# A change to a kernel

A Trainium2 kernel in raw Bass. Each change is traced through the code before it is run; then its result is given, and at the end why.

## The inputs

From the reference program:

~~~python
D_MODEL = 1024
BATCH = 1
SEQ = 512
DEPTH = 2
DEC_BATCH = 8
DEC_SEQ = 1
PAST_LEN = 512
PAGE_SIZE = 128
N_EVEN = (DEPTH + 1) // 2
N_ODD = DEPTH // 2
RMS_EPS = 1e-6
NEG = -1e30
HEAD_DIM = 64
A_HEADS = 8
A_WIDTH = A_HEADS * HEAD_DIM
A_BRANCHES = ((128, 1), (512, 4), (2048, 16))
A_MAX_WINDOW = 2048
A_KEYS = 128
A_BLOCK = 128
POOL_WINDOWS = (2, 4, 8, 16)
POOL_GROUPS = 4
POOL_WIDTH = D_MODEL - A_WIDTH
POOL_GROUP_DIM = POOL_WIDTH // POOL_GROUPS
POOL_HIST = max(POOL_WINDOWS) - 1
EVEN_IN = 3 * A_WIDTH + POOL_WIDTH
EVEN_MIX = A_WIDTH + POOL_WIDTH
GDN_HEADS = 8
GDN_DK = 128
GDN_DV = 128
GDN_QK = GDN_HEADS * GDN_DK
GDN_VW = GDN_HEADS * GDN_DV
GDN_CONV_CH = 2 * GDN_QK + GDN_VW
CONV_WIDTH = 4
GDN_CHUNK = 64
ODD_IN = GDN_CONV_CH + GDN_VW + 2 * GDN_HEADS
FFN_HIDDEN = -(-8 * D_MODEL // (3 * 256)) * 256
kernel_name = 'hybrid_dilated_pool_gdn_decoder_step'
F32 = jnp.float32
~~~

The reference program's inputs, by name, type and shape:

~~~text
x_prompt: float32 [1, 512, 1024]
x_sample: float32 [8, 1, 1024]
state_a_k: float32 [1, 8, 512, 8, 64]
state_a_v: float32 [1, 8, 512, 8, 64]
state_pool: float32 [1, 8, 15, 512]
state_conv: float32 [1, 8, 3, 3072]
state_gdn: float32 [1, 8, 8, 128, 128]
norm_mix: float32 [2, 1024]
norm_ffn: float32 [2, 1024]
w_in_a: float32 [1, 1024, 2048]
w_out_a: float32 [1, 1024, 1024]
w_pool: float32 [1, 4, 128, 128]
pool_scale: float32 [1, 512]
w_in_c: float32 [1, 1024, 4112]
w_conv_c: float32 [1, 4, 3072]
a_log_c: float32 [1, 8]
dt_bias_c: float32 [1, 8]
norm_out_c: float32 [1, 128]
w_out_c: float32 [1, 1024, 1024]
w_ffn_gate: float32 [2, 1024, 2816]
w_ffn_up: float32 [2, 1024, 2816]
w_ffn_down: float32 [2, 2816, 1024]
norm_final: float32 [1024]
~~~

## The kernel

This version passes the check below. Parts that the changes do not touch are left out, as marked.

~~~python
import math
from contextlib import ExitStack
import concourse.bass as bass
import numpy as np
from concourse import mybir
F32 = mybir.dt.float32
F32R = mybir.dt.float32r
ALU = mybir.AluOpType
ACT = mybir.ActivationFunctionType
AX = mybir.AxisListType
P = 128
D_MODEL = 1024
SEQ = 512
NS = 8
T = SEQ + NS
TH = T // 2
KD = D_MODEL // P
HEADS = 8
HD = 64
A_W = HEADS * HD
PAST = 512
POOL_HIST = 15
POOL_WINDOWS = (2, 4, 8, 16)
QB = SEQ // P
# ... lines 25 to 27 left out
GH = 8
CONV = 4
QK = GH * P
SLOT = 2048
LEVELS = (1, 2, 4, 8, 16, 32, 64)
# ... lines 33 to 35 left out
KEYS_B = 96
# ... lines 37 to 40 left out
N_FFN = 2 * FT + KD * len(PARTS)
N_IN_C = N_FFN0 + N_FFN
# ... lines 43 to 47 left out
C_ID = 0
# ... lines 49 to 51 left out
G_LEVEL = 0
# ... lines 53 to 88 left out
def decode_table():
    dist = [PAST - t for t in range(PAST - KEYS_A, PAST)] + [PAST - 4 * r for r in range(KEYS_B)] + [0]
    rows = [[8.0 * (log_count(d) - slope(h) * d) for d in dist] for _ in range(NS) for h in range(HEADS)]
    return np.asarray(rows, np.float32)
def pool_table():
    rows = [[1.0 / min(t + 1, w) for t in range(SEQ)] + [1.0 / w] * NS for w in POOL_WINDOWS]
# ... lines 95 to 101 left out
        self.sem, self.names, self.n = sem, {x: n for n, x in enumerate(names)}, 0
        assert len(self.names) == len(names)
    def at(self, name, turn=0):
        return turn * len(self.names) + self.names[name] + 1
    def all(self, turn=1):
        return turn * len(self.names)
    def done(self, name, instruction):
        assert self.names[name] == self.n % len(self.names), (name, self.n)
        self.n += 1
        instruction.then_inc(self.sem, 1)
def build(nc, a, o):
    ctx = ExitStack()
    with ctx:
        def sem(name):
            return ctx.enter_context(nc.semaphore(name))
# ... lines 117 to 122 stand in the diff
        wconv = sb("wconv", [CONV, 3 * GH])
        rstd = sb("rstd", T)
        ssum = sb("ssum", T)
        sq = sb("sq", [2, T])
# ... lines 127 to 142 left out
        with ExitStack() as s:
# ... lines 144 to 163 left out
            with ExitStack() as s1:
# ... lines 165 to 169 left out
                pooled = sb("pooled", [2, T], F32, s1)
        with ExitStack() as s:
            gate_n = sb("gate_n", T, F32, s)
            gate_s = sb("gate_s", T, F32, s)
# ... lines 174 to 180 stand in the diff
            cprod = sb("cprod", [3 * GH, NS], F32, s)
            rows = sb("rows", T, F32, s)
            acol = sb("acol", 4, F32, s)
            tokcols = sb("tokcols", [QB, 64], F32, s)
# ... lines 185 to 194 left out
            with ExitStack() as s1:
                qn = sb("qn", T, F32, s1)
                kn = sb("kn", T, F32, s1)
                rowsel = sb("rowsel", T, F32, s1)
                gcb = sb("gcb", T, F32, s1)
                egb = sb("egb", T, F32, s1)
                betab = sb("betab", T, F32, s1)
# ... lines 202 to 208 stand in the diff
                    rqk = sb("rqk", [2, T], F32, s2)
                with ExitStack() as s2:
                    lev = sb("lev", [2, QB, P], F32, s2)
                    sb("unused", 2 * (T - SEQ), F32, s2)
                    tinv = sb("tinv", [QB, P], F32, s2)
                    tinvT = sb("tinvT", [QB, P], F32, s2)
                    sb("unused2", 2 * (T - SEQ), F32, s2)
                    qg = sb("qg", T, F32, s2)
                    kbg = sb("kbg", T, F32, s2)
                    attT = sb("attT", [QB, P], F32, s2)
                    vb = sb("vb", [QB, P], F32, s2)
                    kdec = sb("kdec", [QB, P], F32, s2)
                    t_all = sb("t_all", [QB, P], F32, s2)
                    kq = sb("kq", [NS, 2], F32, s2)
                    sm = sb("sm", [7, NS], F32, s2)
                    state = sb("state", P, F32, s2)
# ... lines 225 to 235 stand in the diff
        acc = ctx.enter_context(nc.psum_tensor("acc", [P, 4, 512], F32))
        aux = ctx.enter_context(nc.psum_tensor("aux", [P, 4, 512], F32))
        def halves(x):
# ... lines 239 to 244 stand in the diff
            return acc[:, 2 * slot:2 * slot + 2, 0:TH]
        def auxv(pair):
            return aux[:, 2 * pair:2 * pair + 2, 0:TH]
        def column(tensor, n):
            return tensor[:, n:n + 1] if isinstance(n, int) else tensor[:, bass.ds(n, 1)]
        ident = const[:, C_ID:C_ID + P]
# ... lines 251 to 330 left out
        at = {e: Steps(sem(f"mix_{e}"), n) for e, n in
              {"pe": pe_att, "dve": dve_att, "act": act_att, "pool": pool_att}.items()}
        pre = {e: Steps(sem(f"pre_{e}"), n) for e, n in {
            "pe": ["chist0", "chist1", "ab", "rows_turned"],
# ... lines 335 to 343 stand in the diff
            "act": ["tap_q", "tap_k", "silu_q", "silu_k", "silu_g"],
# ... lines 345 to 357 stand in the diff
            "pe": ["v0", "o0", "s0"] + [f"{x}{c}" for c in range(1, QB) for x in ("ks", "v", "o", "s")] + ["dx", "dqk", "dk_turned", "dv_turned", "osum", "outer"],
            "act": [f"v{c}" for c in range(QB)] + ["oT", "o_sq", "o_ln", "o_rs", "g_hi"],
            "dve": ["s0", "r1", "s1", "r2", "s2", "r3", "s3", "dv", "dqk", "do", "d_rows", "dvexp", "s_new", "on", "og", "g_lo"],
# ... lines 361 to 371 left out
        def _(sp):
# ... lines 373 to 386 left out
            sp.dma_start(o["conv_sample"][0, :, 0:CONV - 2, :], a["state_conv"][0, :, 1:CONV - 1, :]).then_inc(copied, 16)
            def cached(dst, src, b0, signal):
                cache = src[0, b0:b0 + 4].rearrange("b t h d -> t b (h d)")
                sp.dma_start(dst[:, :, 0, :], cache[PAST - KEYS_A:PAST]).then_inc(signal, 16)
                sp.dma_start(dst[0:KEYS_B, :, 1, :], cache[0:PAST - KEYS_A:4]).then_inc(signal, 16)
            def own_row(dst, r, b0, signal):
                for b in range(4):
                    sp.dma_start(dst[KEYS_B:KEYS_B + 1, b, 1, :], z_tok[b0 + b:b0 + b + 1, r, :]).then_inc(signal, 16)
# ... lines 395 to 429 left out
            def turn(it, ahead=None, a_on=True, b_on=True):
# ... lines 431 to 441 left out
                if a_on:
                    sp.wait_ge(a_dve.sem, a_dve.at("z_v", it - 1))
# ... lines 444 to 485 left out
        def _(pe):
# ... lines 487 to 501 left out
            def norm_sum(k):
# ... lines 503 to 505 left out
                mm.then_inc(ss_full, 1)
# ... lines 507 to 524 left out
            U.done("par", nc.tensor.transpose(aux[:, 3, 64:64 + 96], par_rows[0:96, 1], ident[0:96, 0:96]))
# ... lines 526 to 599 left out
            def turn_probs(h, b):
# ... lines 601 to 609 left out
                for k in range(b + 1):
                    tr = nc.tensor.transpose(aux[:, 2, k * P:(k + 1) * P], prob[:, h % 2, off + k * P:off + (k + 1) * P], ident)
                A.done(f"p_turned{h}{b}", tr)
            def weigh(h, b):
# ... lines 614 to 617 left out
                for k in range(b + 1):
                    mm = nc.tensor.matmul(aux[:, 3, b * HD:(b + 1) * HD], probT[:, b % 2, k * P:(k + 1) * P],
                                          v_tok[:, k, h * HD:(h + 1) * HD], start=k == 0, stop=k == b)
                A.done(f"pv{h}{b}", mm)
            def samples(h, b):
# ... lines 623 to 638 left out
                if (h, b) == (7, 0):
                    pe.wait_ge(dve_at.sem, dve_at.at("dec_pT"))
                    pe.wait_ge(cv_in, 96)
                    for sample in range(NS):
# ... lines 643 to 645 left out
                        for t in range(4):
                            c = (t * NS + sample) * 2
                            two = slice(sample * HEADS + 2 * t, sample * HEADS + 2 * t + 2)
                            nc.tensor.matmul(acc[:, 0, c:c + 2], vals[:, sample % 4, 0, t * P:(t + 1) * P], dec_pT[:, 0, two], start=True, stop=False)
                            mm = nc.tensor.matmul(acc[:, 0, c:c + 2], vals[0:KEYS_B + 1, sample % 4, 1, t * P:(t + 1) * P],
                                                  dec_pT[0:KEYS_B + 1, 1, two], start=False, stop=True)
                    A.done("dec_out", mm)
            for h in range(HEADS + 1):
# ... lines 654 to 661 left out
                if h:
                    weigh(h - 1, QB - 1)
                    if h % 2 == 0:
                        t = h // 2 - 1
                        pe.wait_ge(dve_at.sem, dve_at.at(f"o{h - 1}"))
                        for b in range(QB):
                            tr = nc.tensor.transpose(aux[:, 2, b * P:(b + 1) * P], o_tok[:, b], ident)
# ... lines 669 to 674 left out
            R = pre["pe"]
# ... lines 676 to 678 left out
            for half in range(2):
                for t in range(12):
                    tile = 12 * half + t
                    tr = nc.tensor.transpose(aux[:, half, t * 24:(t + 1) * 24], crow[0:24, tile * P:(tile + 1) * P], ident[0:24, 0:24])
                R.done(f"chist{half}", tr)
            pe.wait_ge(pre["dve"].sem, pre["dve"].at("wab_lo"))
            for w, x, part in ((wab_hi, h_hi, 0), (wab_hi, h_lo, 1), (wab_lo, h_hi, 2)):
                pe.wait_ge(h_hi_made, KD * 3)
                pe.wait_ge(h_lo_made, KD * 3)
                for k in range(KD):
                    for b in range(2):
# ... lines 690 to 700 stand in the diff
                    pe.wait_ge(acc_read, n - 1)
                    pe.wait_ge(w_hi_made, n + 1)
                if j == 4:
                    pe.wait_ge(w_lo_made, n + 1)
                w, x = ((w_hi, h_hi), (w_hi, h_lo), (w_lo, h_hi))[j // 2]
                for k in range(4 * (j % 2), 4 * (j % 2) + 4):
                    for b in range(2):
                        last = nc.tensor.matmul(acc[:, 2 * slot + b, 0:TH], w[:, slot, k * P:(k + 1) * P],
# ... lines 709 to 720 stand in the diff
                            wait(gg["dve"], "z_q" if j == 12 else "z_k", it)
                        product_sixth(N_IN_C + 4 * it + j // 6, j // 6 % 2, j % 6)
                def tail_rows(stage, h, name, n, zslot, slot):
                    pe.wait_ge(acc_read, n + 1)
                    stage.done(f"tail_{name}", nc.tensor.transpose(acc[0:11, 2 * slot, TH:TH + P], zc[:, zslot, SEQ:CONV - 1 + T], ident))
                def spread(name, lhs, rhs):
                    for b in range(2):
                        mm = nc.tensor.matmul(aux[:, b, 0:TH], lhs, rhs[:, b * TH:(b + 1) * TH], start=True, stop=True)
                    A.done(name, mm)
                def by_chunk(name, bank, lhs, rhs):
                    for c in range(QB):
                        mm = nc.tensor.matmul(aux[:, bank, c * P:(c + 1) * P], lhs(c), rhs(c), start=True, stop=True)
                    A.done(name, mm)
                def turned(name, bank, src):
                    for c in range(QB):
                        tr = nc.tensor.transpose(aux[:, bank, c * P:(c + 1) * P], src(c), ident)
# ... lines 737 to 757 stand in the diff
                        B.done(f"ks{c}", nc.tensor.matmul(aux[:, 2, 0:P], kbg[:, c * P:(c + 1) * P], state[:], start=True, stop=True))
                def chunk_v(c):
                    if b_on:
# ... lines 761 to 763 left out
                def chunk_o(c):
                    if b_on:
                        wait(gb["act"], f"v{c}", hb)
                        if c:
                            nc.tensor.matmul(aux[:, 3, c * P:(c + 1) * P], state[:], qg[:, c * P:(c + 1) * P], start=True, stop=False)
# ... lines 769 to 777 stand in the diff
                    if b_on:
                        wait(ga["dve"], "attT", hb)
                    spread("gc", delta[0:64, G_HALF + P:G_HALF + 2 * P], rowsel[0:64])
                if b_on:
# ... lines 782 to 785 left out
                if a_on:
                    wait(ga["act"], "egb", ha)
                    spread("beta", delta[0:64, G_HALF:G_HALF + P], rowsel[0:64])
                chunk_o(0)
                weights_product(3)
                if a_on:
                    wait(ga["act"], "sq_q", ha)
# ... lines 793 to 798 stand in the diff
                    spread("ss_k", ones, sqg[:, 1])
                chunk_v(1)
                weights_product(5)
# ... lines 802 to 805 left out
                if a_on:
                    wait(ga["dve"], "kn", ha)
# ... lines 808 to 814 left out
                if a_on:
                    wait(ga["dve"], "one", ha)
# ... lines 817 to 826 left out
                if b_on:
                    pe.wait_ge(s_read, 16 * hb + 16)
                    wait(gb["dve"], f"s{QB - 1}", hb)
                    for b in range(NS):
                        mm = nc.tensor.matmul(aux[:, 2, 2 * b:2 * b + 2], s_in[:, b], kq[:, b], start=True, stop=True)
# ... lines 832 to 845 left out
                if b_on:
                    wait(gb["act"], "o_sq", hb)
                    wait(gb["dve"], "d_rows", hb)
                    for b in range(2):
                        mm = nc.tensor.matmul(auxv(1)[:, b], ones, osq[:, b * TH:(b + 1) * TH], start=True, stop=True)
# ... lines 851 to 853 left out
                if b_on:
                    wait(gb["dve"], "dvexp", hb)
                    wait(gb["act"], "o_ln", hb)
                    for b in range(2):
                        mm = nc.tensor.matmul(aux[:, 2 + b], kv_rows[0:NS, 0], dvexp[0:NS, b], start=True, stop=True)
# ... lines 859 to 871 left out
                if a_on:
                    wait(ga["act"], "silu_v", ha)
# ... lines 874 to 894 left out
            for b in range(QB + 1):
                rows_b = P if b < QB else NS
                pe.wait_ge(fd.sem, fd.at(f"y{KD - 1}") if b < 2 else fd.at(f"y_tok{b - 2}"))
                for m in range(KD):
                    tr = nc.tensor.transpose(acc[0:rows_b, m // 4 + 2 * (b % 2), (m % 4) * P:(m % 4 + 1) * P], y_fin[:, m, b * P:b * P + rows_b], ident)
                Z.done(f"y{b}", tr)
        @block.scalar
        def _(act):
            def convert(n, slot, turn):
                act.wait_ge(w_loaded[slot], 16 * turn + 16)
                if not isinstance(n, int) or n >= 2:
                    act.wait_ge(acc_full, n - 1)
                nc.scalar.activation(w_hi[:, slot], w_raw[:, slot], ACT.Copy).then_inc(w_hi_made, 1)
            def gamma(k, m):
                return column(par, KD * NORM_ROWS[k] + m)
            def norm_tile(k, m, slot, x_sem, x_at):
# ... lines 911 to 914 left out
                if k < 4:
                    nc.scalar.activation(h_hi[:, m], xT[:, m], ACT.Copy, scale=gamma(k, m)).then_inc(h_hi_made, 1)
                nc.scalar.activation(sq[:, slot], xT[:, m], ACT.Square).then_inc(sq_made, 1)
            def norm_factor(k):
                nc.scalar.preload_act_table_set("natural_log_exp_and_others")
                act.wait_ge(ss_full, k + 1)
                nc.scalar.activation(halves(rstd), auxv(0), ACT.Ln, bias=eps_col, scale=1.0 / D_MODEL).then_inc(ln_made, 1)
                act.wait_ge(ln_made, k + 1)
                nc.scalar.activation(rstd[:], rstd[:], ACT.Exp, scale=-0.5).then_inc(rstd_made, 1)
            def ffn(k, base, g_base):
                norm_factor(k)
                nc.scalar.preload_act_table_set("silu_and_others")
                for part, kt in enumerate(PARTS):
                    with act.Fori(0, kt) as i:
# ... lines 929 to 935 left out
                        nc.scalar.activation(g_hi[:, i], gu[:], ACT.Copy).then_inc(g_hi_made, 1)
# ... lines 937 to 961 left out
            act.wait_ge(up["dve"].sem, up["dve"].at("par"))
# ... lines 963 to 1008 left out
            R = pre["act"]
            norm_factor(2)
# ... lines 1011 to 1016 stand in the diff
            R.done("exp_sp", nc.scalar.activation(abt[32:40, 1], abt[32:40, 1], ACT.Exp))
            act.wait_ge(R.sem, R.at("exp_sp"))
            R.done("ln_sp", nc.scalar.activation(abt[32:40, 1], abt[32:40, 1], ACT.Ln, bias=one_col[32:40]))
            R.done("exp_a", nc.scalar.activation(acol[32:40, 2:3], acol[32:40, 0:1], ACT.Exp))
            G, A, B = gg["act"], ga["act"], gb["act"]
            def turn(it, g_on, a_on, b_on):
                ha, hb = it - 1, it - 2
# ... lines 1024 to 1033 stand in the diff
                        if c:
                            wait(gb["pe"], f"s{c - 1}", hb)
                        B.done(f"v{c}", nc.scalar.activation(vnew[:], aux[:, 2, P:2 * P], ACT.Copy))
                def last_tap(stage, name, r, h, zslot, n):
                    act.wait_ge(acc_read, n + 1)
                    apart(act)
                    stage.done(f"tap_{name}", nc.scalar.activation(y[:, r], zc[:, zslot, CONV - 1:], ACT.Copy,
                                                                   scale=column(wconv[:, CONV - 1], r * GH + h)))
                def silu(stage, name, h, out):
# ... lines 1043 to 1055 stand in the diff
                v_new(0)
                if a_on:
                    wait(gg["act"], "silu_k", ha)
                    A.done("sq_q", nc.scalar.activation(sqg[:, 0], y[:, 0], ACT.Square))
# ... lines 1060 to 1069 left out
                    wait(ga["dve"], "edk", ha)
# ... lines 1071 to 1074 left out
                if g_on:
                    convert(n0 + 2, 0, N_IN_C // 2 + 2 * it + 1)
                    if a_on:
                        wait(ga["dve"], "qn", ha)
# ... lines 1079 to 1085 left out
                if g_on:
                    convert(n0 + 3, 1, N_IN_C // 2 + 2 * it + 1)
                    if a_on:
                        wait(ga["dve"], "kn", ha)
                    last_tap(G, "k", 1, it, 1, n0 + 1)
                to_t(2)
# ... lines 1092 to 1117 stand in the diff
                    wait(gb["dve"], "og", hb)
                    apart(act)
                    B.done("g_hi", nc.scalar.activation(g_hi[:, hb], yo[:], ACT.Copy))
                if g_on:
                    act.wait_ge(acc_read, n0 + 3)
# ... lines 1123 to 1138 left out
        def _(dve):
            def convert(n, slot):
                dve.wait_ge(w_hi_made, n + 1)
                nc.vector.tensor_tensor(w_lo[:, slot], w_raw[:, slot], w_hi[:, slot].bitcast(F32), ALU.subtract).then_inc(w_lo_made, 1)
            def norm_tile(k, m, x_sem=None, x_at=None):
# ... lines 1144 to 1146 left out
                nc.vector.scalar_tensor_tensor(h_lo[:, m], xT[:, m], column(par, KD * NORM_ROWS[k] + m), h_hi[:, m].bitcast(F32),
                                               ALU.mult, ALU.subtract).then_inc(h_lo_made, 1)
            def add_to_stream(n, m, slot):
                dve.wait_ge(acc_full, n + 1)
                nc.vector.tensor_tensor(halves(xT[:, m]), accv(slot), halves(xT[:, m]), ALU.add).then_inc(acc_read, 1)
            def scaled(out, n, slot):
                dve.wait_ge(acc_full, n + 1)
                nc.vector.tensor_tensor(halves(out), accv(slot), halves(rstd), ALU.mult).then_inc(acc_read, 1)
            def ffn(k, base, g_base):
                dve.wait_ge(rstd_made, k + 1)
                for part, kt in enumerate(PARTS):
                    with dve.Fori(0, kt) as i:
# ... lines 1159 to 1165 left out
                        nc.vector.tensor_tensor(gu[:], up_n[:], gate_s[:], ALU.mult).then_inc(gu_made, 1)
# ... lines 1167 to 1185 left out
            dve.wait_ge(upe.sem, upe.at("par"))
            U.done("par", nc.vector.tensor_copy(par[:, 0:45], aux[:, 3, 0:45]))
# ... lines 1188 to 1317 left out
            R, ppe, pact, ppool = pre["dve"], pre["pe"], pre["act"], pre["pool"]
            def own(steps, name, turn=0):
                dve.wait_ge(steps.sem, steps.at(name, turn))
            dve.wait_ge(rstd_made, 3)
            own(pact, "wab_hi")
            R.done("wab_lo", nc.vector.tensor_tensor(wab_lo[:], wab_pad[:], wab_hi[:].bitcast(F32), ALU.subtract))
            for half in range(2):
# ... lines 1325 to 1330 stand in the diff
                    own(R, "sum1")
                R.done(f"prod{i}", nc.vector.tensor_tensor(dst[:], chist[:, :, :, i], wconv[:, i].unsqueeze(2).to_broadcast([P, 3 * GH, NS]), ALU.mult))
                if i:
                    own(R, f"prod{i}")
# ... lines 1335 to 1353 left out
            R.done("cum", nc.vector.tensor_tensor_scan(rows[32:40], delta[32:40, G_KEEP:G_KEEP + T], abt[32:40, 0], 0.0, ALU.mult, ALU.add))
            own(ppe, "rows_turned")
            R.done("tokcols", nc.vector.tensor_copy(tokcols[:].rearrange("p c m -> p (c m)"), aux[:, 0, 0:256]))
            G, A, B = gg["dve"], ga["dve"], gb["dve"]
            identity = ident.unsqueeze(1).to_broadcast([P, QB, P])
            def turn(it, g_on, a_on, b_on):
                ha, hb = it - 1, it - 2
                n0 = N_IN_C + 4 * it
                def wait(steps, name, h):
                    dve.wait_ge(steps.sem, steps.at(name, h))
# ... lines 1364 to 1367 left out
                def conv(stage, name, r, h, zslot):
                    wait(ga["act"] if name == "v" else gg["act"], f"tap_{name}", h)
                    for i in range(CONV - 1):
                        stage.done(f"tap_{name}{i}", nc.vector.scalar_tensor_tensor(
                            y[:, r, 0:SEQ], zc[:, zslot, i:i + SEQ], column(wconv[:, i], r * GH + h), y[:, r, 0:SEQ], ALU.mult, ALU.add))
                        wait(stage, f"tap_{name}{i}", h)
                    stage.done(f"tap_{name}3", nc.vector.tensor_tensor(y[:, r, SEQ:T], y[:, r, SEQ:T], cprod[:, r * GH + h], ALU.add))
                def rows_out(stage, name, r, h, slot):
                    wait(ga["pe"] if name == "v" else gg["pe"], f"tail_{name}", h)
                    stage.done(f"z_{name}", nc.vector.tensor_copy(z_rows[0:11, r], acc[0:11, 2 * slot, TH:TH + P]))
# ... lines 1378 to 1388 stand in the diff
                    wait(gb["pe"], f"s{c}", hb)
                    if c == 0:
                        B.done("s0", nc.vector.tensor_copy(state[:], aux[:, 2, 2 * P:3 * P]))
                    else:
                        wait(B, f"s{c - 1}", hb)
                        B.done(f"s{c}", nc.vector.scalar_tensor_tensor(state[:], state[:], sm[:, 6, c:c + 1], aux[:, 2, 2 * P:3 * P], ALU.mult, ALU.add))
                def residue(c):
# ... lines 1396 to 1410 stand in the diff
                if a_on:
                    rows_out(A, "v", 2, ha, 1)
                    wait(ga["act"], "gcb", ha)
                    A.done("diff", nc.vector.tensor_tensor(decay[:], chunks(gcb), chunk_col(32), ALU.subtract))
                    A.done("edk", nc.vector.tensor_tensor(edk[:], chunks(gcb)[:, :, P - 1], tokcols[:, :, bass.ds(32 + ha, 1)].rearrange("p c m -> p (c m)"), ALU.subtract))
# ... lines 1416 to 1418 left out
                    A.done("qn", nc.vector.tensor_tensor(qn[:], y[:, 0], rqk[:, 0], ALU.mult))
                    wait(ga["act"], "rs_k", ha)
                    A.done("kn", nc.vector.tensor_tensor(kn[:], y[:, 1], rqk[:, 1], ALU.mult))
                residue(2)
                if a_on:
                    wait(ga["act"], "decay", ha)
                    A.done("bdecay", nc.vector.scalar_tensor_tensor(bdecay[:].rearrange("p c m -> p (c m)"), betab[:, 0:SEQ], -1.0,
# ... lines 1426 to 1458 stand in the diff
                    B.done("dv", nc.vector.tensor_tensor(sm[:, 2], sm[:, 1], sx[:, :, 0], ALU.subtract))
                    wait(B, "dv", hb)
# ... lines 1461 to 1472 stand in the diff
                    wait(B, "d_rows", hb)
# ... lines 1474 to 1494 stand in the diff
                    wait(ga["pe"], "turn_k", ha)
                    wait(ga["act"], "edk", ha)
                    A.done("kdec", nc.vector.tensor_tensor(kdec[:], blocks(aux[:, 3]), edk[:].unsqueeze(2).to_broadcast([P, QB, P]), ALU.mult))
                    A.done("dkq", nc.vector.tensor_tensor(sm[:, 0], qn[:, SEQ:T], kn[:, SEQ:T], ALU.mult))
                    wait(ga["act"], "silu_v", ha)
                    A.done("dvb", nc.vector.tensor_tensor(sm[:, 1], y[:, 2, SEQ:T], betab[:, SEQ:T], ALU.mult))
# ... lines 1501 to 1506 stand in the diff
                if a_on:
# ... lines 1508 to 1523 stand in the diff
            turn(GH, False, True, True)
            turn(GH + 1, False, False, True)
            with dve.Fori(0, KD // 2) as i:
# ... lines 1527 to 1541 left out
        def _(pool):
            def add_squares(k):
# ... lines 1544 to 1547 left out
                def add(i):
                    for s in range(2):
# ... lines 1550 to 1553 left out
                        nc.gpsimd.tensor_tensor(ssum[:], ssum[:], sq[:, s], ALU.add).then_inc(ss_added, 1)
# ... lines 1555 to 1568 left out
            for g in range(4):
                pool.wait_ge(acc_read, g + 1)
                src = zT[:, 12 + g]
                for n in range(g + 1):
                    dst, s = run[:, n % 2], 1 << n
# ... lines 1574 to 1596 left out
            R = pre["pool"]
# ... lines 1598 to 1601 left out
            pool.dma_start(delta[:], a["delta_table"]).then_inc(delta_in, 16)
# ... lines 1603 to 1607 left out
            pool.wait_ge(acc_read, N_IN_C)
# ... lines 1609 to 1611 left out
            pool.wait_ge(wab_in, 16)
            pool.wait_ge(R.sem, R.at("wab_zero"))
            R.done("wab_pad_b", nc.gpsimd.tensor_copy(wab_pad[:, :, 0:GH], wab_raw[:, :, 0:GH]))
# ... lines 1615 to 1620 stand in the diff
                def wait(steps, name, h):
                    pool.wait_ge(steps.sem, steps.at(name, h))
                def level(n):
                    if a_on:
                        mask = delta[:, G_LEVEL + n * P:G_LEVEL + (n + 1) * P].unsqueeze(1).to_broadcast([P, QB, P])
                        A.done(f"lev{n}", nc.gpsimd.tensor_tensor(lev[:, n % 2], lowT[:], mask, ALU.mult))
                if a_on:
                    if b_on:
                        wait(ga["pe"], "beta", hb)
                    A.done("rowsel", nc.gpsimd.tensor_tensor(rowsel[0:64], rows[0:64], delta[0:64, bass.ds(G_SEL + ha, 1)].to_broadcast([64, T]), ALU.mult))
# ... lines 1631 to 1638 stand in the diff
                    for n in (3, 4):
                        wait(ga["pe"], f"p{n - 2}", ha)
                        level(n)
# ... lines 1642 to 1681 left out
~~~

## The check

Each version is built for the chip and then run in the instruction-level simulator with its race detector on. The run must end, and the outputs must be finite and agree with the reference within bounds. A version can fail by a data race, a semaphore race, a deadlock, NaN or inf, wrong values, a read of memory that it has not written, or a refusal by the build. The simulator fills memory that was never written with NaN and refuses most reads of bytes that still belong to an earlier tile.

## Change 1, to the kernel above

~~~diff
--- before.py
+++ after.py
@@ -117,6 +117,7 @@
         def sb(name, cols, dt=F32, stack=ctx):
             shape = [P, *cols] if isinstance(cols, (list, tuple)) else [P, cols]
             return stack.enter_context(nc.sbuf_tensor(name, shape, dt))
+        NL = len(LEVELS)
         xT = sb("xT", [KD, T])
         const = sb("const", C_END)
         par = sb("par", 48)
@@ -174,7 +175,7 @@
             up_n = sb("up_n", T, F32, s)
             gu = sb("gu", T, F32, s)
         with ExitStack() as s:
-            zc = sb("zc", [2, CONV - 1 + T], F32, s)
+            zc = sb("zc", [3, CONV - 1 + T], F32, s)
             y = sb("y", [3, T], F32, s)
             delta = sb("delta", G_END, F32, s)
             chist = sb("chist", [3 * GH, NS, CONV - 1], F32, s)
@@ -202,7 +203,7 @@
                 decay = sb("decay", [QB, P], F32, s1)
                 bdecay = sb("bdecay", [QB, P], F32, s1)
                 lowT = sb("lowT", [QB, P], F32, s1)
-                ip = sb("ip", [QB, P], F32, s1)
+                ip = sb("ip", [NL - 1, QB, P], F32, s1)
                 edk = sb("edk", QB, F32, s1)
                 with ExitStack() as s2:
                     sqg = sb("sqg", [2, T], F32, s2)
@@ -225,11 +226,10 @@
                     resid = sb("resid", P, F32, s2)
                     vnew = sb("vnew", P, F32, s2)
                     yo = sb("yo", T, F32, s2)
-                    osq = sb("osq", T, F32, s2)
-                    ors = sb("ors", T, F32, s2)
                     s_in = sb("s_in", [NS, P], F32, s2)
                     dvexp = sb("dvexp", [2, SEQ], F32, s2)
                     kv_rows = sb("kv_rows", [2, P], F32, s2)
+        osq, ors = sq[:, 0], sq[:, 1]
         with ExitStack() as s:
             y_fin = sb("y_fin", [KD, T], F32, s)
             y_tok = sb("y_tok", [QB + 1, D_MODEL], F32, s)
@@ -239,6 +239,11 @@
             return x.rearrange("p (b t) -> p b t", b=2)
         def apart(engine):
             engine.nop()
+        def half_cols(x, n, second=False):
+            k = x.rearrange("p c (k two s) -> p (c k) two s", two=2, s=1 << n)
+            return k[:, :, 1 if second else 0, :]
+        def packed(bank, n):
+            return aux[:, bank, 0:SEQ // 2].rearrange("p (k s) -> p k s", s=1 << n)
         def blocks(x):
             return x.rearrange("p (c m) -> p c m", m=P)
         def accv(slot):
@@ -335,9 +340,8 @@
             "act": ["wab_hi", "exp_b", "exp_sp", "ln_sp", "exp_a"],
             "dve": ["wab_lo", "chist0", "chist1", "prod0", "prod1", "sum1", "prod2", "sum2", "ab",
                     "beta1", "beta", "dt", "abs", "sp", "nega", "g", "cum", "tokcols"],
-            "pool": ["zc", "wab_zero", "wab_pad_b", "wab_pad_a", "rows_zero"],
+            "pool": ["zc", "wab_zero", "wab_pad_b", "wab_pad_a", "rows_zero", "ip_ones"],
         }.items()}
-        NL = len(LEVELS)
         taps = lambda r: [f"tap_{r}{i}" for i in range(4)]
         gg = {e: Steps(sem(f"heads_g_{e}"), n) for e, n in {
             "pe": ["tail_q", "tail_k"],
@@ -345,13 +349,13 @@
             "dve": ["z_q"] + taps("q") + ["z_k"] + taps("k"),
         }.items()}
         ga = {e: Steps(sem(f"heads_a_{e}"), n) for e, n in {
-            "pe": ["tail_v", "gc", "beta", "ss_q", "ss_k", "kk", "t_turned", "p1", "t1", "u1", "p2", "t2", "u2", "p3", "t3", "u3",
-                   "p4", "t4", "u4", "p5", "t5", "u5", "turn_k", "p6", "turn_v", "u6", "qk"],
+            "pe": ["gc", "beta", "ss_q", "tail_v", "ss_k", "kk", "t_turned", "p1", "t1", "p2", "u1", "t2", "p3", "u2", "t3",
+                   "p4", "u3", "t4", "p5", "u4", "t5", "turn_k", "p6", "u5", "turn_v", "u6", "qk"],
             "act": ["tap_v", "gcb", "egb", "sq_q", "sq_k", "ln_q", "rs_q", "ln_k", "rs_k", "decay", "edk", "tinv",
-                    "t1", "t2", "t3", "t4", "kq_k", "kq_q", "silu_v", "t5"],
-            "dve": taps("v") + ["betab", "z_v", "diff", "edk", "qn", "kn", "bdecay", "low", "one", "ip1", "u1", "ip2", "u2",
-                                "qg", "kb", "kbg", "ip3", "u3", "ip4", "u4", "ip5", "u5", "kdec", "dkq", "dvb", "keep_k", "keep_e", "keep_c",
-                                "ip6", "vb", "u6", "attT"],
+                    "t1", "t2", "t3", "t4", "silu_v", "t5", "kq_k", "kq_q"],
+            "dve": ["betab", "z_v", "diff", "edk", "qn", "kn", "bdecay", "diag", "low", "one"] + taps("v") + ["ip1", "u1", "ip2", "u2",
+                                "ip3", "u3", "ip4", "qg", "kb", "kbg", "u4", "ip5", "kdec", "dkq", "dvb", "keep_k", "keep_e", "keep_c",
+                                "u5", "ip6", "vb", "t_first", "u6", "attT"],
             "pool": ["rowsel", "mask"] + [f"lev{n}" for n in range(NL)],
         }.items()}
         gb = {e: Steps(sem(f"heads_b_{e}"), n) for e, n in {
@@ -690,11 +694,6 @@
                         mm = nc.tensor.matmul(aux[0:64, 2 + b, 0:TH], w[:, k], x[:, k, b * TH:(b + 1) * TH],
                                               start=part == 0 and k == 0, stop=part == 2 and k == KD - 1)
             R.done("ab", mm)
-            pe.wait_ge(pre["dve"].sem, pre["dve"].at("cum"))
-            for c in range(QB):
-                tr = nc.tensor.transpose(aux[:, 0, c * 64:(c + 1) * 64], rows[0:64, c * P:(c + 1) * P], ident[0:64, 0:64])
-            R.done("rows_turned", tr)
-            pe.wait_ge(pre["dve"].sem, pre["dve"].at("tokcols"))
             G, A, B = gg["pe"], ga["pe"], gb["pe"]
             def product_sixth(n, slot, j):
                 if j == 0:
@@ -709,12 +708,19 @@
                                                 x[:, k, b * TH:(b + 1) * TH], start=j == 0 and k == 0, stop=j == 5 and k == KD - 1)
                 if j == 5:
                     last.then_inc(acc_full, 1)
+            for j in range(12):
+                product_sixth(N_IN_C + j // 6, j // 6, j % 6)
+            pe.wait_ge(pre["dve"].sem, pre["dve"].at("cum"))
+            for c in range(QB):
+                tr = nc.tensor.transpose(aux[:, 0, c * 64:(c + 1) * 64], rows[0:64, c * P:(c + 1) * P], ident[0:64, 0:64])
+            R.done("rows_turned", tr)
+            pe.wait_ge(pre["dve"].sem, pre["dve"].at("tokcols"))
             def turn(it, g_on, a_on, b_on):
                 ha, hb = it - 1, it - 2
                 def wait(steps, name, h):
                     pe.wait_ge(steps.sem, steps.at(name, h))
                 def weights_product(j):
-                    if g_on:
+                    if g_on and (a_on or j >= 12):
                         if j == 6 and a_on:
                             wait(ga["dve"], "z_v", ha)
                         if j in (12, 18):
@@ -737,21 +743,29 @@
                     A.done(name, tr)
                 def cols(x):
                     return lambda c: x[:, c * P:(c + 1) * P]
+                def by_half(name, bank, n, lhs, x, second=False):
+                    for c in range(QB):
+                        mm = nc.tensor.matmul(aux[:, bank, c * P // 2:(c + 1) * P // 2].rearrange("p (k s) -> p k s", s=1 << n), lhs(c),
+                                              half_cols(x[:, c:c + 1], n, second), start=True, stop=True)
+                    A.done(name, mm)
                 def level_p(n):
                     if not a_on:
                         return
                     wait(ga["act"], "tinv" if n == 1 else f"t{n - 1}", ha)
+                    wait(ga["pool"], f"lev{n}", ha)
+                    by_half(f"p{n}", 0, n, lambda c: lev[:, n % 2, c], tinv)
                     if n > 1:
-                        wait(ga["dve"], f"u{n - 1}", ha)
-                    wait(ga["pool"], f"lev{n}", ha)
-                    by_chunk(f"p{n}", 0, lambda c: lev[:, n % 2, c], lambda c: tinv[:, c])
+                        turned(f"u{n - 1}", 1, lambda c: tinv[:, c])
                 def level_t(n):
                     if not a_on:
                         return
                     wait(ga["dve"], f"ip{n}", ha)
+                    if n > 1:
+                        wait(ga["dve"], f"u{n - 1}", ha)
                     if n < NL - 1:
-                        by_chunk(f"t{n}", 1, lambda c: tinvT[:, c], lambda c: ip[:, c])
-                    by_chunk(f"u{n}", 0, lambda c: ip[:, c], lambda c: tinvT[:, c])
+                        by_half(f"t{n}", 1, n, lambda c: tinvT[:, c], ip[:, n - 1])
+                    else:
+                        by_half(f"u{n}", 0, n, lambda c: ip[:, n - 1, c], tinvT, True)
                 def chunk_k(c):
                     if b_on:
                         wait(gb["dve"], f"s{c - 1}", hb)
@@ -769,9 +783,6 @@
                         B.done(f"o{c}", nc.tensor.matmul(aux[:, 3, c * P:(c + 1) * P], vnew[:], attT[:, c], start=c == 0, stop=True))
                         B.done(f"s{c}", nc.tensor.matmul(aux[:, 2, 2 * P:3 * P], kdec[:, c], vnew[:], start=True, stop=True))
                 weights_product(0)
-                if a_on:
-                    wait(gg["dve"], "z_k", ha)
-                    tail_rows(A, ha, "v", N_IN_C + 4 * ha + 3, 0, 1)
                 weights_product(1)
                 if a_on:
                     wait(ga["pool"], "rowsel", ha)
@@ -793,6 +804,9 @@
                     wait(ga["dve"], "betab", ha)
                     spread("ss_q", ones, sqg[:, 0])
                 chunk_k(1)
+                if a_on:
+                    wait(gg["dve"], "z_k", ha)
+                    tail_rows(A, ha, "v", N_IN_C + 4 * ha + 3, 2, 1)
                 weights_product(4)
                 if a_on:
                     wait(ga["act"], "ln_q", ha)
@@ -1011,6 +1025,7 @@
             pre_dve = pre["dve"]
             act.wait_ge(pre["pool"].sem, pre["pool"].at("wab_pad_a"))
             R.done("wab_hi", nc.scalar.activation(wab_hi[:], wab_pad[:], ACT.Copy))
+            convert(N_IN_C + 1, 1, N_IN_C // 2)
             act.wait_ge(pre_dve.sem, pre_dve.at("ab"))
             R.done("exp_b", nc.scalar.activation(abt[0:8, 0], ab[0:8], ACT.Exp, scale=-1.0))
             act.wait_ge(pre_dve.sem, pre_dve.at("abs"))
@@ -1024,10 +1039,13 @@
                 n0 = N_IN_C + 4 * it
                 def wait(steps, name, h):
                     act.wait_ge(steps.sem, steps.at(name, h))
-                def to_t(n, dst="t"):
+                def to_t(n):
                     if a_on:
                         wait(ga["pe"], "t_turned" if n == 0 else f"t{n}", ha)
-                        A.done("tinv" if n == 0 else f"t{n}", nc.scalar.activation(tinv[:].rearrange("p c m -> p (c m)"), aux[:, 1], ACT.Copy))
+                        if n == 0:
+                            A.done("tinv", nc.scalar.activation(tinv[:].rearrange("p c m -> p (c m)"), aux[:, 1], ACT.Copy))
+                        else:
+                            A.done(f"t{n}", nc.scalar.activation(half_cols(tinv, n), packed(1, n), ACT.Copy))
                 def v_new(c):
                     if b_on:
                         wait(gb["pe"], f"v{c}", hb)
@@ -1043,13 +1061,13 @@
                     wait(ga["dve"] if name == "v" else gg["dve"], f"tap_{name}3", h)
                     stage.done(f"silu_{name}", nc.scalar.activation(out, out, ACT.Silu))
                 nc.scalar.preload_act_table_set("natural_log_exp_and_others")
-                if g_on:
+                if g_on and a_on:
                     convert(n0 + 1, 1, N_IN_C // 2 + 2 * it)
                 if a_on:
                     if b_on:
                         wait(ga["pe"], "turn_v", hb)
                         wait(ga["dve"], "dvb", hb)
-                    last_tap(A, "v", 2, ha, 0, n0 - 1)
+                    last_tap(A, "v", 2, ha, 2, n0 - 1)
                     wait(ga["pe"], "gc", ha)
                     A.done("gcb", nc.scalar.activation(halves(gcb), auxv(0), ACT.Copy))
                     A.done("egb", nc.scalar.activation(halves(egb), auxv(0), ACT.Exp))
@@ -1092,26 +1110,27 @@
                 if b_on:
                     wait(B, "oT", hb)
                     wait(gb["dve"], "do", hb)
-                    B.done("o_sq", nc.scalar.activation(osq[:], yo[:], ACT.Square))
+                    B.done("o_sq", nc.scalar.activation(osq, yo[:], ACT.Square))
                 to_t(3)
                 if b_on:
                     wait(gb["pe"], "osum", hb)
                     B.done("o_ln", nc.scalar.activation(halves(ors), auxv(1), ACT.Ln, bias=eps_col, scale=1.0 / P))
                     wait(B, "o_ln", hb)
-                    B.done("o_rs", nc.scalar.activation(ors[:], ors[:], ACT.Exp, scale=-0.5))
+                    B.done("o_rs", nc.scalar.activation(ors, ors, ACT.Exp, scale=-0.5))
                 to_t(4)
                 nc.scalar.preload_act_table_set("silu_and_others")
+                if a_on:
+                    silu(A, "v", ha, y[:, 2])
+                if g_on:
+                    silu(G, "q", it, y[:, 0])
+                    silu(G, "k", it, y[:, 1])
+                to_t(5)
                 if a_on:
                     wait(ga["dve"], "kbg", ha)
                     if b_on:
                         wait(gb["pe"], "dx", hb)
                     A.done("kq_k", nc.scalar.activation(kq[:, :, 0], kbg[:, SEQ:T], ACT.Copy))
                     A.done("kq_q", nc.scalar.activation(kq[:, :, 1], qg[:, SEQ:T], ACT.Copy))
-                    silu(A, "v", ha, y[:, 2])
-                if g_on:
-                    silu(G, "q", it, y[:, 0])
-                    silu(G, "k", it, y[:, 1])
-                to_t(5)
                 if g_on:
                     convert(n0 + 4, 0, N_IN_C // 2 + 2 * it + 2)
                 if b_on:
@@ -1325,6 +1344,7 @@
                 own(ppe, f"chist{half}")
                 R.done(f"chist{half}", nc.vector.tensor_copy(chist[:, 12 * half:12 * half + 12].rearrange("p t b i -> p (t b i)"), aux[:, half, 0:288]))
             own(R, "chist1")
+            convert(N_IN_C + 1, 1)
             for i in range(CONV - 1):
                 dst = cprod if i == 0 else ctmp
                 if i == 2:
@@ -1378,11 +1398,21 @@
                 def one_plus_p(n):
                     if a_on:
                         wait(ga["pe"], f"p{n}", ha)
-                        A.done(f"ip{n}", nc.vector.tensor_tensor(ip[:], blocks(aux[:, 0]), identity, ALU.add))
+                        one = ident.rearrange("p (k two s) -> p k two s", two=2, s=1 << n)[:, :, 0, :]
+                        k = P // (2 << n)
+                        A.done(f"ip{n}", nc.vector.tensor_tensor(
+                            half_cols(ip[:, n - 1], n).rearrange("p (c k) s -> p c k s", c=QB), packed(0, n).rearrange("p (c k) s -> p c k s", c=QB),
+                            one.unsqueeze(1).to_broadcast([P, QB, k, 1 << n]), ALU.add))
                 def to_tT(n):
                     if a_on:
+                        if n == NL - 1:
+                            wait(A, f"u{n - 1}", ha)
+                            A.done("t_first", nc.vector.tensor_copy(half_cols(t_all, n), half_cols(tinvT, n)))
                         wait(ga["pe"], f"u{n}", ha)
-                        A.done(f"u{n}", nc.vector.tensor_copy((t_all if n == NL - 1 else tinvT)[:].rearrange("p c m -> p (c m)"), aux[:, 0]))
+                        if n == NL - 1:
+                            A.done(f"u{n}", nc.vector.tensor_copy(half_cols(t_all, n, True), packed(0, n)))
+                        else:
+                            A.done(f"u{n}", nc.vector.tensor_copy(tinvT[:], blocks(aux[:, 1])))
                 def new_state(c):
                     if not b_on:
                         return
@@ -1396,15 +1426,15 @@
                     if b_on:
                         wait(gb["pe"], f"ks{c}", hb)
                         B.done(f"r{c}", nc.vector.tensor_tensor(resid[:], vb[:, c], aux[:, 2, 0:P], ALU.subtract))
-                if g_on:
+                if a_on:
+                    if b_on:
+                        wait(ga["pe"], "tail_v", hb)
+                        wait(ga["act"], "tap_v", hb)
+                    scaled(zc[:, 2, CONV - 1:], n0 - 1, 1)
+                if g_on and a_on:
                     convert(n0 + 1, 1)
-                if a_on:
-                    wait(gg["pe"], "tail_q", ha)
-                    wait(gg["act"], "tap_q", ha)
-                    scaled(zc[:, 0, CONV - 1:], n0 - 1, 1)
                 new_state(0)
                 if a_on:
-                    conv(A, "v", 2, ha, 0)
                     wait(ga["pe"], "beta", ha)
                     A.done("betab", nc.vector.tensor_copy(halves(betab), auxv(0)))
                 residue(1)
@@ -1426,33 +1456,35 @@
                                                                     decay[:].rearrange("p c m -> p (c m)"), ALU.mult, ALU.mult))
                 if g_on:
                     if a_on:
-                        wait(ga["pe"], "tail_v", ha)
+                        wait(gg["pe"], "tail_q", ha)
+                        wait(gg["act"], "tap_q", ha)
                     scaled(zc[:, 0, CONV - 1:], n0, 0)
                 if a_on:
                     wait(A, "bdecay", ha)
                     wait(ga["pe"], "kk", ha)
+                    wait(ga["pool"], "lev0", ha)
+                    A.done("diag", nc.vector.tensor_tensor(tinvT[:], blocks(aux[:, 0]), lev[:, 0], ALU.mult))
                     A.done("low", nc.vector.tensor_tensor(lowT[:], blocks(aux[:, 0]), bdecay[:], ALU.mult))
+                    wait(A, "diag", ha)
+                    A.done("one", nc.vector.tensor_tensor(tinvT[:], tinvT[:], identity, ALU.add))
                 new_state(2)
                 if g_on:
                     convert(n0 + 2, 0)
-                if a_on:
-                    wait(ga["pool"], "lev0", ha)
-                    A.done("one", nc.vector.tensor_tensor(tinvT[:], lev[:, 0], identity, ALU.add))
                 residue(3)
+                if a_on:
+                    conv(A, "v", 2, ha, 2)
+                one_plus_p(1)
                 if g_on:
                     if a_on:
                         dve.wait_ge(zr_stored, 32 * it)
                     rows_out(G, "q", 0, it, 0)
+                new_state(3)
+                if g_on:
                     conv(G, "q", 0, it, 0)
-                one_plus_p(1)
-                new_state(3)
                 to_tT(1)
                 one_plus_p(2)
                 if g_on:
                     scaled(zc[:, 1, CONV - 1:], n0 + 1, 1)
-                to_tT(2)
-                if g_on:
-                    convert(n0 + 3, 1)
                 if b_on:
                     wait(gb["pe"], "dk_turned", hb)
                     sx = aux[:, 2, 0:2 * NS].rearrange("p (b r) -> p b r", r=2)
@@ -1461,12 +1493,11 @@
                     B.done("dqk", nc.vector.tensor_tensor(sm[:, 3], sm[:, 2], aux[:, 2, 2 * NS:3 * NS], ALU.mult))
                     wait(B, "dqk", hb)
                     B.done("do", nc.vector.tensor_tensor(yo[:, SEQ:T], sm[:, 3], sx[:, :, 1], ALU.add))
-                if a_on:
-                    A.done("qg", nc.vector.tensor_tensor(qg[:], qn[:], egb[:], ALU.mult))
-                    A.done("kb", nc.vector.tensor_tensor(kbg[:], kn[:], betab[:], ALU.mult))
-                    wait(A, "kb", ha)
-                    A.done("kbg", nc.vector.tensor_tensor(kbg[:], kbg[:], egb[:], ALU.mult))
+                to_tT(2)
                 one_plus_p(3)
+                if g_on:
+                    convert(n0 + 3, 1)
+                    rows_out(G, "k", 1, it, 1)
                 if b_on:
                     wait(gb["pe"], "dv_turned", hb)
                     B.done("d_rows", nc.vector.tensor_copy(kv_rows[0:NS].rearrange("p r m -> p (r m)"), aux[0:NS, 2, P:3 * P]))
@@ -1474,21 +1505,24 @@
                     B.done("dvexp", nc.vector.tensor_tensor(dvexp[0:NS].rearrange("p a (c m) -> p (a c) m", m=P), kv_rows[0:NS, 1].unsqueeze(1).to_broadcast([NS, NS, P]),
                                                             ident[0:NS, 0:NS].unsqueeze(2).to_broadcast([NS, NS, P]), ALU.mult))
                 to_tT(3)
+                one_plus_p(4)
                 if g_on:
-                    rows_out(G, "k", 1, it, 1)
                     conv(G, "k", 1, it, 1)
-                one_plus_p(4)
-                to_tT(4)
+                if a_on:
+                    A.done("qg", nc.vector.tensor_tensor(qg[:], qn[:], egb[:], ALU.mult))
+                    A.done("kb", nc.vector.tensor_tensor(kbg[:], kn[:], betab[:], ALU.mult))
+                    wait(A, "kb", ha)
+                    A.done("kbg", nc.vector.tensor_tensor(kbg[:], kbg[:], egb[:], ALU.mult))
                 if b_on:
                     wait(gb["pe"], "outer", hb)
                     wait(gb["pool"], "s_decayed", hb)
                     B.done("s_new", nc.vector.tensor_tensor(s_in[:].rearrange("p b m -> p (b m)"), s_in[:].rearrange("p b m -> p (b m)"),
                                                             aux[:, 2:4].rearrange("p a t -> p (a t)"), ALU.add))
+                to_tT(4)
                 one_plus_p(5)
-                to_tT(5)
                 if b_on:
                     wait(gb["act"], "o_rs", hb)
-                    B.done("on", nc.vector.scalar_tensor_tensor(yo[:], yo[:], par[:, 44:45], ors[:], ALU.mult, ALU.mult))
+                    B.done("on", nc.vector.scalar_tensor_tensor(yo[:], yo[:], par[:, 44:45], ors, ALU.mult, ALU.mult))
                     wait(B, "on", hb)
                     B.done("og", nc.vector.tensor_tensor(yo[:], yo[:], gateT[:, hb], ALU.mult))
                 if a_on:
@@ -1501,6 +1535,7 @@
                     A.done("keep_k", nc.vector.tensor_copy(sm[:, 4], kn[:, SEQ:T]))
                     A.done("keep_e", nc.vector.tensor_copy(sm[:, 5], egb[:, SEQ:T]))
                     A.done("keep_c", nc.vector.tensor_copy(sm[:, 6, 0:QB], chunks(egb)[:, :, P - 1]))
+                to_tT(5)
                 one_plus_p(6)
                 if g_on:
                     scaled(gateT[:, it], n0 + 2, 0)
@@ -1508,16 +1543,17 @@
                     wait(ga["pe"], "turn_v", ha)
                     A.done("vb", nc.vector.tensor_tensor(vb[:], blocks(aux[:, 2]), chunk_col(0), ALU.mult))
                 to_tT(6)
+                if a_on:
+                    wait(ga["pe"], "qk", ha)
+                    A.done("attT", nc.vector.tensor_tensor(attT[:], blocks(aux[:, 1]), decay[:], ALU.mult))
                 if g_on:
                     convert(n0 + 4, 0)
-                if a_on:
-                    wait(ga["pe"], "qk", ha)
-                    A.done("attT", nc.vector.tensor_tensor(attT[:], blocks(aux[:, 1]), decay[:], ALU.mult))
                 if b_on:
                     wait(gb["act"], "g_hi", hb)
                     B.done("g_lo", nc.vector.tensor_tensor(g_lo[:, hb], yo[:], g_hi[:, hb].bitcast(F32), ALU.subtract))
                     dve.wait_ge(st_stored, 16 * (it - 1))
             turn(0, True, False, False)
+            own(ppool, "ip_ones")
             turn(1, True, True, False)
             with dve.Fori(2, GH) as it:
                 turn(it, True, True, True)
@@ -1615,6 +1651,7 @@
             R.done("wab_pad_a", nc.gpsimd.tensor_copy(wab_pad[:, :, 32:32 + GH], wab_raw[:, :, GH:2 * GH]))
             R.done("rows_zero", nc.gpsimd.memset(rows[:], 0.0))
             pool.wait_ge(pre["dve"].sem, pre["dve"].all())
+            R.done("ip_ones", nc.gpsimd.tensor_copy(ip[:].rearrange("p n c m -> p (n c) m"), ident.unsqueeze(1).to_broadcast([P, (NL - 1) * QB, P])))
             A, B = ga["pool"], gb["pool"]
             def turn(it, a_on, b_on):
                 ha, hb = it - 1, it - 2
@@ -1631,8 +1668,10 @@
                     wait(ga["dve"], "diff", ha)
                     tri = delta[:, G_TRI:G_TRI + P].unsqueeze(1).to_broadcast([P, QB, P])
                     A.done("mask", nc.gpsimd.tensor_tensor(decay[:], decay[:], tri, ALU.add))
+                    wait(ga["dve"], "bdecay", ha)
+                    mask0 = delta[:, G_LEVEL:G_LEVEL + P].unsqueeze(1).to_broadcast([P, QB, P])
+                    A.done("lev0", nc.gpsimd.tensor_tensor(lev[:, 0], bdecay[:], mask0, ALU.mult))
                     wait(ga["dve"], "low", ha)
-                    level(0)
                     level(1)
                     wait(ga["dve"], "one", ha)
                     level(2)
~~~

### Trace

1. Hunks in order.
 - `NL` moves up.
 - `zc` goes from 2 to 3 slots, `ip` from 1 to 6 blocks. `osq`, `ors` become views of `sq`.
 - New helpers `half_cols` and `packed`.
 - Step lists: pre pool gains `ip_ones`; `ga` pe, act and dve are reordered, with new `diag` and `t_first`.
 - PE: products N_IN_C and N_IN_C+1 run before `rows_turned`. Levels use half columns. `u{n-1}` is a transpose into aux bank 1. `tail_v` moves and uses zc slot 2.
 - ACT: an early `convert`, half-column `t{n}`, `silu` before `t5`, `kq` after.
 - DVE: an early `convert`, half-column `ip`, `u` read from bank 1, moved conv, qg, z_k and s_new.
 - Pool: `ip_ones`, and `lev0` made from `bdecay`.

2. Is the half-column algebra right? Level n has nonzeros in the second half rows and first half columns of each 2^(n+1) block, and `tinv` is block diagonal at 2^n. So low_n·tinv has only first-half columns. `p{n}` computes those, `ip` adds the identity there, and t changes only those columns of `tinv`. For the last level, `u6` is ip^T·tinvT. The change sits in second-half columns, and `t_first` copies the first halves. `u6` reads all of `ip[:, 5, c]`, whose second halves stay identity from `ip_ones`. Each level has its own block, so no level spoils another's identity columns. The values hold.

3. Shapes. For n=1, `half_cols(tinv)` has k·c = 32·4 = 128 and s = 2; `packed(1,1)` is 256/2 = 128 by 2. For n=6, s = 64 with one k per chunk: 4 by 64. Merging (c k) needs stride 128 = k·2s, which is true. Each matmul writes 64 columns at c·64, inside one bank. `one` broadcasts to [128,4,k,s], three free dims, and the Vector notes in the Trainium skill name three 3-D patterns for tensor_tensor. `ip` and `diag` have one PSUM input each, which the PSUM page of the Trainium skill allows.

4. Do the step lists match issue order, given the assertion in `done`?
 - PE: gc, beta, ss_q, tail_v (after `chunk_k(1)`), ss_k, kk, t_turned, p1, t1, then p2, u1, t2, and so on to t5, turn_k, p6, u5, turn_v, u6, qk. They match.
 - DVE: betab, z_v, diff, edk, qn, kn, bdecay, diag, low, one, taps v, ip1, u1, ip2, u2, ip3, u3, ip4, qg, kb, kbg, u4, ip5, kdec, dkq, dvb, keeps, u5, ip6, vb, t_first, u6, attT. They match.
 - ACT: t4, silu_v, t5, kq_k, kq_q. They match.
 - G list: z_q, taps q, z_k, taps k. In order.

5. Bank 1 at level 2. ACT reads `t1`; PE waits `t1`, writes p2 to bank 0, then transposes `u1` into bank 1. DVE copies `u1`; `level_t(2)` waits `ip2` and `u1` before `t2` writes bank 1. At level 6, `u6` goes to bank 0 after `ip6`, and bank 1 is free for `qk` because `wait(ga["dve"], f"u{n - 1}", ha)` covers u5. For bank 0, p{n+1} follows ACT's t{n}, which follows ip{n}. No pair of engines meets in a bank.

6. `tinv` is rewritten in place. ACT's t2 write waits PE `t2`, issued after the `u1` transpose and p2; PE matmuls complete in program order. Closed.

7. `lev0` now runs at `bdecay`. `sqg` sits on the bytes of `lev`; could PE still read it? `bdecay` follows `kn`, which waits `rs_k`, which needs PE `ss_k`. Reads are over. The last turn's p6 read of `lev[:, 0]` precedes DVE `u6`. Then `lev2` overwrites slot 0 only after `wait(ga["dve"], "one", ha)`, past `diag`. `diag` writes `tinvT`, which lies over `rqk`; qn and kn read that earlier, and `bdecay` is waited on.

8. `zc` slot 2. `scaled(zc[:, 2...])` waits `tail_v` and `tap_v` of hb; ACT and PE wait acc_read n0, which this op raises. `conv` v waits `tap_v`, so the same-engine read is covered too. Slot 0 now waits `tail_q` and `tap_q`. The first three columns of slot 2 come from pool step `zc`, whose line is left out, so nothing is claimed about it.

9. Early products. Turn 0 skips j<12 and the n0+1 converts; the preamble supplies both, in order. PE's product N_IN_C+1 waits w_lo_made N_IN_C+2. DVE raises that after chist1, waiting ACT's convert after `wab_hi`, whose own wait is on pool. PE reached chist1 and ab already, so there is no cycle. The load by SP is left out.

10. `tail_v` and acc bank 2. Product n0+1 (slot 1) starts at j=6 behind `z_v`. DVE's `z_v` needs `beta`, ks1 and tail_v, all issued by PE before `weights_product(4)`. No cycle.

11. `one_plus_p(1)` now precedes z_q, and product j=12 waits z_q. If PE asks for j=12 before p1 it deadlocks; the placement is left out. By ss_k only j=5 has been reached and t_turned comes soon after, so p1 probably precedes 12. z_k moves ahead of u3, which asks less of PE, since `level_t(4)` still waits ip4. s_new ahead of u4 still precedes ip5, as it did.

12. ACT before t5: `silu_k` waits tap_k3, which DVE issues after ip4. DVE's conv k needs `tap_k`, issued before `to_t(2)`. `dvb` needs `silu_v`, already issued. `kq_k` waits kbg and dx. No cycle.

13. `ip_ones` writes after pre dve `all()`, so the transposes, ab and cum are done. DVE waits `own(ppool, "ip_ones")` before turn 1; turn 0 never touches `ip`. Its bytes are written before any read.

14. `osq` and `ors` in `sq`: norm 2 ended before the heads began (rstd_made 3), and the next norm's squares follow products fed by g_hi, after `on` and `og`. Both are plain APs, so `halves(ors)` works.

15. `t_first` writes `t_all` while PE could read it for hb? DVE has waited `turn_v` in this turn, and chunk work lies earlier on PE. Closed.

16. Space: zc +2092 B, ip +10240 B, osq and ors −4160 B. The total cannot be formed from the printed lines.

17. Weighing: no fault is met. The riskiest new access is PE's transpose `u{n-1}` and DVE's copy of it in bank 1, closed by `wait(ga["dve"], f"u{n - 1}", ha)` before `t{n}`. What remains open is hidden: the zc fill, the space total and the position of j=12. The forecast is a pass.

Verdict before the run: it passes the check (chance of passing: 77 in 100).

### Result

The version passed the check.

## Why change 1 passed

A near version failed with a data race:

~~~text
RaceCondition: Single-core race (core 0)
READ(tinvT) without proper synchronization with prior op WRITE(tinvT) which is DVE instruction #514, but this READ is only synchronized with DVE instructions through #512.
Prior Instruction I-8044 : DVE TensorTensor wait:S[heads_a_pool]>=3 out=[dt.float32@tinvT_set:[[512, 128], [1, 512]]] in=[dt.float32@aux_set:[[2048, 128], [1, 512]], dt.float32@lev_set:[[1024, 128], [1, 512]]] op=AluOpType.mult  update:S[heads_a_dve]++1
[cut]
~~~

From that version to this one:

~~~diff
--- before.py
+++ after.py
@@ -1466,4 +1466,5 @@
                     A.done("diag", nc.vector.tensor_tensor(tinvT[:], blocks(aux[:, 0]), lev[:, 0], ALU.mult))
                     A.done("low", nc.vector.tensor_tensor(lowT[:], blocks(aux[:, 0]), bdecay[:], ALU.mult))
+                    wait(A, "diag", ha)
                     A.done("one", nc.vector.tensor_tensor(tinvT[:], tinvT[:], identity, ALU.add))
                 new_state(2)
~~~

The change splits the old step `one`. Before, it read `lev[:, 0]` and wrote `tinvT`. Now `diag` writes `tinvT` from aux bank 0 times `lev[:, 0]`, `low` follows, and `one` reads `tinvT` and rewrites it in place. That makes a new DVE read of bytes DVE has just written. `wait(A, "diag", ha)` orders it.

The near version lacks only that line. Its message gives the prior write as DVE #514, a `TensorTensor` multiply of `aux_set` and `lev_set` into `tinvT_set`. Its wait `S[heads_a_pool]>=3` is `lev0`, third in the pool list after `rowsel` and `mask`, so #514 is `diag`. The message does not name the reader; it is likely `one`, synchronized with DVE only through #512. The message shows the rule: program order on DVE does not count as ordering for a read after a write.

The Trainium skill's VectorE page agrees that the DRAIN does not make such a read safe, but it also says one intervening DVE op removed the staleness it measured. Here `low` stands between, so the checker is stricter than that measurement; the near version on a chip is not run.

The level chain holds by `wait(ga["dve"], f"u{n - 1}", ha)` before `t{n}`, and the constant columns of `ip` by `own(ppool, "ip_ones")`.

The trace in hindsight. The forecast was right, but no step tested the place where the near version broke. Step 7 passes over `diag` for its overlap with `rqk` and never asks what orders `one` behind it; step 17 names bank 1 as the riskiest access instead. Steps 5, 6 and 13 closed real risks by printed lines.

Step 11 is false in "By ss_k only j=5 has been reached": `weights_product(4)` stands before `spread("ss_k", ones, sqg[:, 1])` and `weights_product(5)` after it, so j=4 is the last reached there.

Step 11 guessed where j=12 falls, step 4 listed PE steps whose calls are partly left out, and steps 8, 9 and 16 left the `zc` fill, the SP load and the space total open. The pass settles these for the build and the simulator.

To carry over. When one VectorE step is split so that a later VectorE instruction reads what an earlier one wrote, look for a wait that covers the earlier step, such as one on its own semaphore count, or an explicit drain before the read, even with another instruction between them.
